# Reworked tail of the kernel: last column group of the second FFN matmul, its RMS norm, and the split residual add and output stores

A Trainium2 kernel in raw Bass, reviewed for correctness before it was run.

## The reference

~~~python
import math
import jax, jax.numpy as jnp
from jax import lax
import numpy as np
D_MODEL = 2048
BATCH = 1
SEQ = 256
DEPTH = 1
SB_HEADS = 4
SB_HEAD_DIM = 256
SB_WIDTH = SB_HEADS * SB_HEAD_DIM
Q_BLOCK = 128
K_BLOCK = 128
GM_GROUPS = 4
GM_CHUNK = 128
GM_WIDTH = 512
GM_GROUP_DIM = GM_WIDTH // GM_GROUPS
S5_WIDTH = 512
S5_GROUP_DIM = 16
S5_GROUPS = S5_WIDTH // S5_GROUP_DIM
S5_STATE = 64
S5_DT_MIN = 1e-3
S5_DT_MAX = 1e-1
N_BRANCH = 3
MEM_LEN = 256
X_HEADS = 4
X_HEAD_DIM = 128
X_WIDTH = X_HEADS * X_HEAD_DIM
FFN_HIDDEN = ((8 * D_MODEL + 3 * 256 - 1) // (3 * 256)) * 256
RMS_EPS = 1e-6
OFF_Q = SB_WIDTH
OFF_K = OFF_Q + SB_WIDTH
OFF_V = OFF_K + SB_WIDTH
OFF_GM = OFF_V + 2 * GM_WIDTH
OFF_S5 = OFF_GM + S5_WIDTH
N_IN = OFF_S5 + N_BRANCH * D_MODEL
kernel_name = "hybrid_sb_gmlp_s5_gated_block"
def rms_norm(x, gain):
    xf = x.astype(jnp.float32)
    y = xf * lax.rsqrt(jnp.mean(xf * xf, axis=-1, keepdims=True) + RMS_EPS)
    return (y * gain.astype(jnp.float32)).astype(x.dtype)
def stick_breaking_attention(q, k, v):
    b, h, s, dh = q.shape
    nb = s // Q_BLOCK
    scale = dh ** -0.5
    kb_idx = jnp.arange(K_BLOCK)
    u_strict = (kb_idx[:, None] > kb_idx[None, :]).astype(jnp.float32)
    outs = []
    for i in range(nb):
        klen = (i + 1) * Q_BLOCK
        nkb = klen // K_BLOCK
        qi = q[:, :, i * Q_BLOCK:(i + 1) * Q_BLOCK]
        ki = k[:, :, :klen]
        vi = v[:, :, :klen]
        z = jnp.einsum('bhqd,bhkd->bhqk', qi, ki, preferred_element_type=jnp.float32) * scale
        qpos = i * Q_BLOCK + jnp.arange(Q_BLOCK)
        mask = jnp.arange(klen)[None, :] < qpos[:, None]
        ls_neg = jax.nn.log_sigmoid(-z)
        log_1m = jnp.where(mask, ls_neg, 0.0).reshape(b, h, Q_BLOCK, nkb, K_BLOCK)
        local = jnp.einsum('bhqcj,js->bhqcs', log_1m, u_strict)
        blk = jnp.sum(log_1m, axis=-1)
        c_idx = jnp.arange(nkb)
        m_strict = (c_idx[:, None] > c_idx[None, :]).astype(jnp.float32)
        carry = jnp.einsum('bhqc,cd->bhqd', blk, m_strict)
        log_w = (z + ls_neg).reshape(b, h, Q_BLOCK, nkb, K_BLOCK) + local + carry[..., None]
        w = jnp.where(mask, jnp.exp(log_w.reshape(b, h, Q_BLOCK, klen)), 0.0)
        o = jnp.einsum('bhqk,bhkd->bhqd', w.astype(v.dtype), vi, preferred_element_type=jnp.float32)
        outs.append(o.astype(v.dtype))
    return jnp.concatenate(outs, axis=2)
def spatial_gating(uv, v_gain, w_s, b_s):
    u, v = jnp.split(uv, 2, axis=-1)
    v = rms_norm(v, v_gain)
    b, s, _ = v.shape
    vc = v.reshape(b, s // GM_CHUNK, GM_CHUNK, GM_GROUPS, GM_GROUP_DIM)
    causal = jnp.tril(jnp.ones((GM_CHUNK, GM_CHUNK), dtype=bool))
    w = jnp.where(causal[None], w_s, 0.0).astype(v.dtype)
    mixed = jnp.einsum('gts,bcsgd->bctgd', w, vc) + b_s.T.astype(v.dtype)[None, None, :, :, None]
    return u * mixed.reshape(b, s, GM_WIDTH)
def _ssm_combine(left, right):
    a1r, a1i, b1r, b1i = left
    a2r, a2i, b2r, b2i = right
    return (a2r * a1r - a2i * a1i,
            a2r * a1i + a2i * a1r,
            a2r * b1r - a2i * b1i + b2r,
            a2r * b1i + a2i * b1r + b2i)
def s5_layer(u, lam_re, lam_im, log_dt, b_re, b_im, c_re, c_im, d_skip, w_glu):
    bsz, s, _ = u.shape
    f32 = jnp.float32
    ug = u.reshape(bsz, s, S5_GROUPS, S5_GROUP_DIM).astype(f32)
    lr, li = lam_re.astype(f32), lam_im.astype(f32)
    dt = jnp.exp(log_dt.astype(f32))[:, None]
    mag = jnp.exp(lr * dt)
    a_re, a_im = mag * jnp.cos(li * dt), mag * jnp.sin(li * dt)
    den = lr * lr + li * li
    x_ = a_re - 1.0
    f_re = (x_ * lr + a_im * li) / den
    f_im = (a_im * lr - x_ * li) / den
    br, bi = b_re.astype(f32), b_im.astype(f32)
    bb_re = f_re[..., None] * br - f_im[..., None] * bi
    bb_im = f_re[..., None] * bi + f_im[..., None] * br
    bu_re = jnp.einsum('bsgc,gnc->bsgn', ug, bb_re)
    bu_im = jnp.einsum('bsgc,gnc->bsgn', ug, bb_im)
    shp = (1, s, S5_GROUPS, S5_STATE)
    ar = jnp.broadcast_to(a_re[None, None], shp)
    ai = jnp.broadcast_to(a_im[None, None], shp)
    _, _, x_re, x_im = lax.associative_scan(_ssm_combine, (ar, ai, bu_re, bu_im), axis=1)
    y = (jnp.einsum('bsgn,gcn->bsgc', x_re, c_re.astype(f32))
         - jnp.einsum('bsgn,gcn->bsgc', x_im, c_im.astype(f32))
         + d_skip.astype(f32).reshape(S5_GROUPS, S5_GROUP_DIM) * ug)
    y = jax.nn.gelu(y.reshape(bsz, s, S5_WIDTH)).astype(u.dtype)
    a, g = jnp.split(y @ w_glu, 2, axis=-1)
    return a * jax.nn.sigmoid(g)
def memory_cross_attention(h, mem_n, w_q, w_kv, w_o):
    b, s, _ = h.shape
    q = (h @ w_q).reshape(b, s, X_HEADS, X_HEAD_DIM)
    k, v = jnp.split(mem_n @ w_kv, 2, axis=-1)
    k = k.reshape(b, MEM_LEN, X_HEADS, X_HEAD_DIM)
    v = v.reshape(b, MEM_LEN, X_HEADS, X_HEAD_DIM)
    z = jnp.einsum('bshd,bmhd->bhsm', q, k, preferred_element_type=jnp.float32) * (X_HEAD_DIM ** -0.5)
    p = jax.nn.softmax(z, axis=-1).astype(v.dtype)
    o = jnp.einsum('bhsm,bmhd->bshd', p, v)
    return o.reshape(b, s, X_WIDTH) @ w_o
def setup_inputs(seed: int = 0) -> dict:
    key = jax.random.key(seed)
    ks = jax.random.split(key, 32)
    L, D = DEPTH, D_MODEL
    def nrm(k, shape, fan_in):
        return jax.random.normal(k, shape, jnp.float32) * (fan_in ** -0.5)
    def gain(k, shape):
        return 1.0 + 0.02 * jax.random.normal(k, shape, jnp.float32)
    n_idx = jnp.arange(S5_STATE, dtype=jnp.float32)
    return {
        "x": jax.random.normal(ks[0], (BATCH, SEQ, D), jnp.float32),
        "mem": jax.random.normal(ks[1], (BATCH, MEM_LEN, D), jnp.float32),
        "mix_pre_gain": gain(ks[2], (L, D)),
        "mix_post_gain": gain(ks[3], (L, D)),
        "w_in": nrm(ks[4], (L, D, N_IN), D),
        "gm_v_gain": gain(ks[5], (L, GM_WIDTH)),
        "gm_w_s": nrm(ks[6], (L, GM_GROUPS, GM_CHUNK, GM_CHUNK), GM_CHUNK),
        "gm_b_s": gain(ks[7], (L, GM_GROUPS, GM_CHUNK)),
        "s5_lam_re": -0.5 + 0.01 * jax.random.normal(ks[8], (L, S5_GROUPS, S5_STATE), jnp.float32),
        "s5_lam_im": jnp.pi * n_idx + 0.01 * jax.random.normal(ks[9], (L, S5_GROUPS, S5_STATE), jnp.float32),
        "s5_log_dt": jax.random.uniform(ks[10], (L, S5_GROUPS), jnp.float32,
                                        minval=math.log(S5_DT_MIN), maxval=math.log(S5_DT_MAX)),
        "s5_b_re": nrm(ks[11], (L, S5_GROUPS, S5_STATE, S5_GROUP_DIM), 2 * S5_GROUP_DIM),
        "s5_b_im": nrm(ks[12], (L, S5_GROUPS, S5_STATE, S5_GROUP_DIM), 2 * S5_GROUP_DIM),
        "s5_c_re": nrm(ks[13], (L, S5_GROUPS, S5_GROUP_DIM, S5_STATE), 2 * S5_STATE),
        "s5_c_im": nrm(ks[14], (L, S5_GROUPS, S5_GROUP_DIM, S5_STATE), 2 * S5_STATE),
        "s5_d": jax.random.normal(ks[15], (L, S5_WIDTH), jnp.float32),
        "s5_w_glu": nrm(ks[16], (L, S5_WIDTH, 2 * S5_WIDTH), S5_WIDTH),
        "w_br_a": nrm(ks[17], (L, SB_WIDTH, D), SB_WIDTH),
        "w_br_b": nrm(ks[18], (L, GM_WIDTH, D), GM_WIDTH),
        "w_br_c": nrm(ks[19], (L, S5_WIDTH, D), S5_WIDTH),
        "w_out": nrm(ks[20], (L, D, D), D),
        "xattn_pre_gain": gain(ks[21], (L, D)),
        "xattn_post_gain": gain(ks[22], (L, D)),
        "mem_gain": gain(ks[23], (L, D)),
        "w_xq": nrm(ks[24], (L, D, X_WIDTH), D),
        "w_xkv": nrm(ks[25], (L, D, 2 * X_WIDTH), D),
        "w_xo": nrm(ks[26], (L, X_WIDTH, D), X_WIDTH),
        "ffn_pre_gain": gain(ks[27], (L, D)),
        "ffn_post_gain": gain(ks[28], (L, D)),
        "w_ffn_in": nrm(ks[29], (L, D, 2 * FFN_HIDDEN), D),
        "w_ffn_out": nrm(ks[30], (L, FFN_HIDDEN, D), FFN_HIDDEN),
    }
def reference(x, mem, mix_pre_gain, mix_post_gain, w_in, gm_v_gain, gm_w_s, gm_b_s,
              s5_lam_re, s5_lam_im, s5_log_dt, s5_b_re, s5_b_im, s5_c_re, s5_c_im, s5_d,
              s5_w_glu, w_br_a, w_br_b, w_br_c, w_out, xattn_pre_gain, xattn_post_gain,
              mem_gain, w_xq, w_xkv, w_xo, ffn_pre_gain, ffn_post_gain, w_ffn_in, w_ffn_out):
    b, s, d = x.shape
    for l in range(DEPTH):
        h = rms_norm(x, mix_pre_gain[l])
        proj = h @ w_in[l]
        q, k, v, gm_uv, s5_u, gates = jnp.split(proj, [OFF_Q, OFF_K, OFF_V, OFF_GM, OFF_S5], axis=-1)
        to_heads = lambda t: t.reshape(b, s, SB_HEADS, SB_HEAD_DIM).transpose(0, 2, 1, 3)
        y_a = stick_breaking_attention(to_heads(q), to_heads(k), to_heads(v))
        y_a = y_a.transpose(0, 2, 1, 3).reshape(b, s, SB_WIDTH) @ w_br_a[l]
        y_b = spatial_gating(jax.nn.gelu(gm_uv), gm_v_gain[l], gm_w_s[l], gm_b_s[l]) @ w_br_b[l]
        y_c = s5_layer(s5_u, s5_lam_re[l], s5_lam_im[l], s5_log_dt[l], s5_b_re[l], s5_b_im[l],
                       s5_c_re[l], s5_c_im[l], s5_d[l], s5_w_glu[l]) @ w_br_c[l]
        g = jax.nn.sigmoid(gates).reshape(b, s, N_BRANCH, d)
        merged = g[:, :, 0] * y_a + g[:, :, 1] * y_b + g[:, :, 2] * y_c
        x = x + rms_norm(merged @ w_out[l], mix_post_gain[l])
        h = rms_norm(x, xattn_pre_gain[l])
        m = rms_norm(mem, mem_gain[l])
        x = x + rms_norm(memory_cross_attention(h, m, w_xq[l], w_xkv[l], w_xo[l]), xattn_post_gain[l])
        h = rms_norm(x, ffn_pre_gain[l])
        gt, up = jnp.split(h @ w_ffn_in[l], 2, axis=-1)
        x = x + rms_norm((jax.nn.silu(gt) * up) @ w_ffn_out[l], ffn_post_gain[l])
    return x
_drawn_inputs = setup_inputs
def setup_inputs(seed=0):
    import zlib
    import numpy as np
    out = dict(_drawn_inputs(seed))
    spreads = {}
    factors = {'mix_pre_gain': 2.837,
     'mix_post_gain': 3.756,
     'gm_v_gain': 8.0,
     'gm_b_s': 6.261,
     's5_lam_re': 64.0,
     's5_lam_im': 33.648,
     's5_log_dt': 34.648,
     's5_b_re': 46.504,
     's5_b_im': 46.784,
     's5_c_re': 46.2,
     's5_c_im': 47.792,
     'xattn_pre_gain': 4.467,
     'xattn_post_gain': 13.451,
     'mem_gain': 3.202,
     'ffn_pre_gain': 11.316,
     'ffn_post_gain': 21.761}
    for name, (base, spread) in spreads.items():
        noise = np.random.default_rng([zlib.crc32(name.encode()), seed]).standard_normal(out[name].shape)
        drawn = base * np.exp(spread * noise) if base else spread * noise
        out[name] = __import__('jax').numpy.asarray(drawn.astype(out[name].dtype))
    for name, factor in factors.items():
        out[name] = (out[name] * factor).astype(out[name].dtype)
    return out
~~~

## The kernel before

This version passed the check below.

Parts that the change does not touch are left out, as marked.

~~~python
from contextlib import ExitStack
import math
import concourse.bass as bass
from concourse import mybir
F32 = mybir.dt.float32
F32R = mybir.dt.float32r
BF16 = mybir.dt.bfloat16
ACT = mybir.ActivationFunctionType
ALU = mybir.AluOpType
AX = mybir.AxisListType
P = 128
HALVES = 2
SEQ = P * HALVES
D = 2048
NC = 512
KT = D // P
UK = 2
RING = 4
CU = KT // UK
HEADS, HDIM = 4, 256
GROUPS, GCHUNK = 4, 128
S5_PAIRS, S5_TILES = 16, 4
STATE, GCH = 64, 16
XHEADS, XDIM = 4, 128
FFN = 5632
OFF_GATES = 3072 + 1024 + 512
OFF_S5 = 3072 + 1024
EPS = 1e-6
U_S5, U_PRE, U_PROJ, U_MID, U_GLU, U_GATE = 0, 8, 32, 96, 104, 108
U_BR, U_OUT, U_MK, U_XQ, U_MV = 172, 204, 236, 244, 252
U_XO, U_FI, U_FO, U_END = 260, 268, 444, 532
G_S5, G_PRE, G_PROJ, G_MID, G_GLU, G_GATE, G_BR, G_OUT, G_MK, G_XQ, G_MV, G_XO, G_FI, G_FO = (
    0, 1, 4, 12, 13, 15, 23, 35, 39, 40, 41, 42, 46, 68)
T_GLU, T_BR, T_X1, T_X2, T_FFN = 0, 2, 10, 18, 26
N_X, N_GM, N_Y1, N_MEM, N_X1, N_Y2, N_X2, N_Y3 = range(8)
C_MIX, C_XAT, C_MEM, C_FFN, C_LRE, C_LIM, C_LDT, C_D, C_BS, C_END = 0, 16, 32, 48, 64, 80, 96, 112, 116, 120
TWO_PI = 2 * math.pi
PI_A = 6.28125
PI_B = 0.0019350051879882812
PI_C = TWO_PI - PI_A - PI_B
ROUND = 1.5 * 2 ** 23
PI_MAX = 3.1415925
class Chain:
    def __init__(self, engine, sem):
        self.engine, self.sem, self.count, self.offset = engine, sem, 0, 0
    def enter(self, reg, first, per):
        self.entered, self.per = self.count, per
        self.offset = (reg - first) * per if first else reg * per
    def leave(self, n):
        assert self.count - self.entered == self.per, (self.count - self.entered, self.per)
        self.count, self.offset = self.entered + n * self.per, 0
    def link(self, instruction):
        instruction.then_inc(self.sem, 1)
        self.count += 1
        self.engine.wait_ge(self.sem, self.offset + self.count)
def trunk(nc, units, x, x_t, mem, mem_t, columns, gm_ws_t, s5_b_t, s5_c_t, gm_v_gain,
          mix_post_gain, xattn_post_gain, ffn_post_gain, out):
    with ExitStack() as ctx:
        base = (nc.sbuf_base + 31) // 32 * 32
        KB = 1024
        def at(name, kb, shape, dt=F32):
            return nc.alloc_sbuf_tensor_at(name, [P] + shape, dt, offset=base + int(kb * KB))
        def ps(name, shape):
            return ctx.enter_context(nc.psum_tensor(name, shape, F32))
        def sem(name):
            return ctx.enter_context(nc.semaphore(name))
# ... lines 67 to 162 left out
        tr = ps("tr", [P, 2, NC])
        def bank(b, h):
            return acc[:, h] if b == 0 else tr[:, h] if b == 3 else side[:, 2 * (b - 1) + h]
        w_landed = [sem(f"w_landed{i}") for i in range(RING)]
# ... lines 167 to 185 left out
        gm_gelu, yc_ready = sem("gm_gelu"), sem("yc_ready")
        qkv_staged, qk_turned, qT_ready, kT_ready, z_done, z_ready, l_ready = (
            sem("qkv_staged"), sem("qk_turned"), sem("qT_ready"), sem("kT_ready"), sem("z_done"),
            sem("z_ready"), sem("l_ready"))
        sp_ready, tail_done, lw_ready, w_exp, wz_ready, ya_done, ya_hi, ya_lo = (
            sem("sp_ready"), sem("tail_done"), sem("lw_ready"), sem("w_exp"), sem("wz_ready"),
            sem("ya_done"), sem("ya_hi"), sem("ya_lo"))
        ws_landed, wsT_ready, mixed_done, yb_ready, yb_turned, yb_hi, yb_lo = (
            sem("ws_landed"), sem("wsT_ready"), sem("mixed_done"), sem("yb_ready"),
            sem("yb_turned"), sem("yb_hi"), sem("yb_lo"))
        mg_ready, xres_landed, gain_landed, mq_landed, m_raw_landed, mq_squared = (
            sem("mg_ready"), sem("xres_landed"), sem("gain_landed"), sem("mq_landed"), sem("m_raw_landed"),
            sem("mq_squared"))
        squared, x1_ready, x2_ready = sem("squared"), sem("x1_ready"), sem("x2_ready")
        k_turned, kx_ready, q_turned, qx_ready = sem("k_turned"), sem("kx_ready"), sem("q_turned"), sem("qx_ready")
        xz_done, xmax_ready, xexp_done, xp_ready, p_turned, pT_ready, xo_done, xo_hi, xo_lo = (
            sem("xz_done"), sem("xmax_ready"), sem("xexp_done"), sem("xp_ready"), sem("p_turned"),
            sem("pT_ready"), sem("xo_done"), sem("xo_hi"), sem("xo_lo"))
        y3_scaled, out_ready, out1_ready, out_landed = (
            sem("y3_scaled"), sem("out_ready"), sem("out1_ready"), sem("out_landed"))
        block = ctx.enter_context(nc.Block())
        x_v = x[0].rearrange("(h p) d -> p h d", p=P)
        mem_v = mem[0].rearrange("(h p) d -> p h d", p=P)
        out_v = out[0].rearrange("(h p) d -> p h d", p=P)
        @block.sync
        def _(sp_):
            def load(u, slot):
                if not isinstance(u, int) or u >= RING:
                    sp_.wait_ge(lo_ready, u - (RING - 1))
                src = units[u] if isinstance(u, int) else units[bass.ds(u, 1)].rearrange("o p n -> (o p) n")
                sp_.dma_start(raw[:, slot].rearrange("p a b -> p (a b)"), src).then_inc(w_landed[slot], 16)
            def load_x_turned(j):
                ks = slice(UK * j, UK * (j + 1))
                sp_.dma_start(x_raw[:, ks], x_t[:, ks]).then_inc(xT_landed[j], 16)
            def load_x(n):
                sp_.dma_start(x_tok[:, :, n * NC:(n + 1) * NC], x_v[:, :, n * NC:(n + 1) * NC]).then_inc(x_landed[n], 16)
            for j in range(RING):
                load_x_turned(j)
                load(j, j)
            for j in range(RING, CU):
                load_x_turned(j)
            for j in range(RING, CU):
                load(j, j % RING)
                load_x(j - RING)
            with sp_.Fori(CU // RING, U_END // RING) as i:
                for slot in range(RING):
                    load(i * RING + slot, slot)
            for h in range(HALVES):
                sp_.wait_ge(out_ready, h + 1)
                sp_.dma_start(out_v[:, h, 0:NC], xres[:, h, 0:NC]).then_inc(out_landed, 16)
            for n in range(1, 4):
                sp_.wait_ge(out_ready, n + 2)
                sp_.wait_ge(out1_ready, n)
                sp_.dma_start(out_v[:, :, n * NC:(n + 1) * NC], xres[:, :, n * NC:(n + 1) * NC]).then_inc(out_landed, 16)
            sp_.wait_ge(out_landed, 16 * 5)
        @block.gpsimd
        def _(pool):
            own = Chain(pool, pool_own)
            g = nc.gpsimd
            g.memset(warm[:], 0.0).then_inc(warm_ready, 1)
            g.memset(halfpi[:], math.pi / 2).then_inc(const_ready, 1)
            own.link(g.memset(ident[:], 0.0))
            g.affine_select(out=ident[:], in_=ident[:], compare_op=ALU.not_equal, fill=1.0, base=0,
                            pattern=[[-1, P]], channel_multiplier=1).then_inc(const_ready, 1)
            own.link(g.memset(ones[:], 1.0))
            g.affine_select(out=lt[:], in_=ones[:], compare_op=ALU.is_gt, fill=0.0, base=0,
                            pattern=[[1, P]], channel_multiplier=-1).then_inc(const_ready, 1)
            g.affine_select(out=gt[:], in_=ones[:], compare_op=ALU.is_gt, fill=0.0, base=0,
                            pattern=[[-1, P]], channel_multiplier=1).then_inc(const_ready, 1)
            g.affine_select(out=le[:], in_=ones[:], compare_op=ALU.is_ge, fill=0.0, base=0,
                            pattern=[[1, P]], channel_multiplier=-1).then_inc(const_ready, 1)
            g.dma_start(B_all[:], s5_b_t).then_inc(b_landed, 16)
            g.dma_start(C_all[:], s5_c_t).then_inc(c_landed, 16)
            pool.wait_ge(prm_sin, 2)
            own.link(g.memset(cosT[:, :, 0:1], 1.0))
            own.link(g.memset(sinT[:, :, 0:1], 0.0))
            for k in range(7):
                L = 1 << k
# ... lines 264 to 280 left out
            for h in range(HALVES):
                pool.wait_ge(acc_taken[h], G_S5 + 1)
            pool.wait_ge(b_landed, 16)
            stage_s5(0)
            with pool.Fori(1, S5_TILES) as i:
                pool.wait_ge(s5_turned, i)
                pool.wait_ge(s5_bu, i)
                stage_s5(i)
            def stage_head(i):
# ... lines 290 to 294 left out
            for h in range(HALVES):
                pool.wait_ge(acc_taken[h], G_MID)
            pool.wait_ge(gT_ready, 4)
            stage_head(0)
            load_ws(0)
            with pool.Fori(1, HEADS) as i:
                pool.wait_ge(ya_done, i)
                stage_head(i)
                pool.wait_ge(wsT_ready, i)
                load_ws(i)
            pool.wait_ge(yb_lo, 4)
            pool.wait_ge(ya_lo, 4)
            g.dma_start(xres[:], x_v).then_inc(xres_landed, 16)
            pool.wait_ge(mg_ready, 4)
            g.dma_start(m_raw[:], mem_t).then_inc(m_raw_landed, 16)
            g.dma_start(mq[:], mem_v).then_inc(mq_landed, 16)
            g.dma_start(post_gain[:], mix_post_gain[0:1].to_broadcast([P, D])).then_inc(gain_landed, 16)
            for h in range(HALVES):
                pool.wait_ge(acc_taken[h], G_OUT + 4)
            g.dma_start(post_gain[:], xattn_post_gain[0:1].to_broadcast([P, D])).then_inc(gain_landed, 16)
            pool.wait_ge(unit_used, U_FO)
            g.dma_start(post_gain3[:], ffn_post_gain[0:1].to_broadcast([P, D])).then_inc(gain_landed, 16)
            for n in range(1, 4):
                pool.wait_ge(y3_scaled, n)
                q = slice(n * NC, (n + 1) * NC)
                g.tensor_tensor(xres[:, 1, q], xres[:, 1, q], yg3[:, 1, q], ALU.add).then_inc(out1_ready, 1)
        @block.scalar
        def _(act):
            own = Chain(act, act_own)
            a_ = nc.scalar
            def r_of(n, h):
                return rstd[:, n, h:h + 1]
            def split(ub, qb, j):
                u = ub + j
                if isinstance(u, int) and u >= U_END:
                    return
                act.wait_ge(w_landed[j % RING], (qb + j // RING + 1) * 16)
                if not isinstance(u, int) or u >= RING:
                    act.wait_ge(unit_used, u - (RING - 1))
                a_.activation(w_hi[:, j % RING], raw[:, j % RING], ACT.Copy).then_inc(hi_ready, 1)
            def wait_acc(h, g, u_last):
                if h == 0:
                    act.wait_ge(acc0_full, g + 1)
                else:
                    act.wait_ge(unit_used, u_last + 1)
            def take(g, u_last, dst, func, norm=None, b=0):
                for h in range(HALVES):
                    wait_acc(h, g, u_last)
                    src = bank(b, h)
                    d = dst(h)
                    if len(d.shape) == 3:
                        src = src.rearrange("p (b c) -> p b c", c=P)
                    a_.activation(d, src, func, scale=r_of(norm, h) if norm is not None else 1.0).then_inc(acc_taken[h], 1)
            def square(g, u_last, n, col, before, b=0):
                for h in range(HALVES):
                    wait_acc(h, g, u_last)
                    a_.activation(junk[:], bank(b, h), ACT.Square,
                                  accum_out=ss[:, n % 4, h, bass.ds(col, 1)]).then_inc(squared, 1)
                    act.wait_ge(squared, before + (h + 1))
            def square_quarter(n, quarter, before):
                for h in range(HALVES):
                    a_.activation(junk[:], xres[:, h, quarter * NC:(quarter + 1) * NC], ACT.Square,
                                  accum_out=ss[:, n % 4, h, quarter:quarter + 1]).then_inc(squared, 1)
                    act.wait_ge(squared, before + h + 1)
            def turn_hi_parts(t, dst, k0, gain=None):
                for b in range(2):
                    act.wait_ge(turned, t + b + 1)
# ... lines 362 to 368 left out
                    last.then_inc(turn_hi, 1)
            def root(n, k):
                act.wait_ge(inv_ready, k + 1)
                a_.activation(rstd[:, n], inv[:, n], ACT.Sqrt).then_inc(rstd_ready, 1)
            def preload(k, func):
                a_.activation(scrap[:, k:k + 1], halfpi[:], func)
# ... lines 375 to 388 left out
            for j in range(CU):
# ... lines 390 to 393 left out
                if 1 <= j < 5:
                    act.wait_ge(x_landed[j - 1], 16)
                    for h in range(HALVES):
                        a_.activation(junk[:], x_tok[:, h, (j - 1) * NC:j * NC], ACT.Square,
                                      accum_out=ss[:, N_X % 4, h, j - 1:j]).then_inc(x_squared, 1)
                        act.wait_ge(x_squared, 2 * j - 1 + h)
                if j == 5:
# ... lines 401 to 407 left out
                if j == 7:
                    act.wait_ge(rstd_ready, 1)
                    take(G_S5, U_S5 + j, lambda h: s5u[:, :, h, :], ACT.Copy, N_X)
                split(U_S5, 0, j + RING)
# ... lines 412 to 421 left out
            with act.Fori(0, 4) as i:
                ub, qb = i * 16 + U_PROJ, i * 4 + U_PROJ // RING
                for j in range(16):
                    if j == 0:
                        act.wait_ge(s5_turned, i + 1)
                        a_.activation(uT[:], side[:, 0, 0:SEQ], ACT.Copy).then_inc(s5_uT, 1)
                    if j % CU == CU - 1:
                        c = j // CU
                        take(i * 2 + (G_PROJ + c), ub + j,
                             lambda h: proj[:, bass.ds(i * 8 + 4 * c, 4), h, :], ACT.Copy, N_X)
                    if j == 15:
                        act.wait_ge(s5_ysb, i + 1)
                        a_.activation(g_sb[:], y_sb[:], ACT.Gelu_apprx_tanh).then_inc(s5_gelu, 1)
                        act.wait_ge(s5_gelu, i + 1)
                        a_.activation(gT_hi[:, bass.ds(i, 1)].rearrange("p k t -> p (k t)"), g_sb[:], ACT.Copy).then_inc(gT_hi_ready, 1)
                    split(ub, qb, j + RING)
            def gelu_step(j):
# ... lines 439 to 493 left out
            for n in range(4):
                for j in range(CU):
# ... lines 496 to 501 left out
                    if j == 5:
                        act.wait_ge(mq_landed, 16)
                        q = slice(n * NC, (n + 1) * NC)
                        own.link(a_.activation(junk[:], mq[:, 0, q], ACT.Square, accum_out=ss[:, N_MEM % 4, 0, n:n + 1]))
                        a_.activation(junk[:], mq[:, 1, q], ACT.Square, accum_out=ss[:, N_MEM % 4, 1, n:n + 1]).then_inc(mq_squared, 1)
                        act.wait_ge(mq_squared, n + 1)
                    if j == 7:
                        square(G_OUT + n, U_OUT + CU * n + j, N_Y1, n, 2 * n + 2, n % 2)
                    split(U_OUT, U_OUT // RING, CU * n + j + RING)
            for j in range(CU):
# ... lines 512 to 517 left out
                if j == 7:
                    act.wait_ge(rstd_ready, 4)
                    take(G_MK, U_MK + j, lambda h: k_tok[:, h].rearrange("p a b -> p (a b)"), ACT.Copy, N_MEM)
                split(U_MK, U_MK // RING, j + RING)
            for j in range(CU):
# ... lines 523 to 526 left out
                if j == 2:
                    act.wait_ge(k_turned, 1)
                    a_.activation(kxT[:, 0:2].rearrange("p a b -> p (a b)"), side[:, 0], ACT.Copy).then_inc(kx_ready, 1)
                if j == 5:
                    root(N_X1, 4)
                if j == 7:
                    act.wait_ge(rstd_ready, 5)
                    take(G_XQ, U_XQ + j, lambda h: q_tok[:, h].rearrange("p a b -> p (a b)"), ACT.Copy, N_X1, 2)
                split(U_XQ, U_XQ // RING, j + RING)
# ... lines 536 to 542 left out
            for j in range(CU):
                if j == 0:
                    act.wait_ge(q_turned, 1)
                    a_.activation(qxT[:, 0:2].rearrange("p a b -> p (a b)"), side[:, 0], ACT.Copy).then_inc(qx_ready, 1)
                if j == 3:
                    act.wait_ge(xmax_ready, 1)
# ... lines 549 to 553 left out
                if j == 6:
                    for hd in range(2):
                        act.wait_ge(p_turned, hd + 1)
                        a_.activation(pT[:, hd].rearrange("p a b -> p (a b)"), side[:, hd], ACT.Copy).then_inc(pT_ready, 1)
                if j == 7:
                    take(G_MV, U_MV + j, lambda h: v_tok[:, h].rearrange("p a b -> p (a b)"), ACT.Copy, N_MEM)
                    for b in range(2):
                        act.wait_ge(xo_done, b + 1)
                        a_.activation(oT_hi[:, 2 * b:2 * b + 2].rearrange("p a b -> p (a b)"), tr[:, b], ACT.Copy).then_inc(xo_hi, 1)
                split(U_MV, U_MV // RING, j + RING)
            for j in range(8):
# ... lines 565 to 570 left out
            turn_hi_parts(T_X2 + 2, xT_hi, 4, C_FFN)
            def ffn_in(i, first):
                ub, qb = i * 16 + U_FI, i * 4 + U_FI // RING
                for j in range(16):
# ... lines 575 to 579 left out
                        root(N_X2, 6)
                    if not first and j == 3:
                        turn_hi_parts(i * 2 + (T_FFN - 2), hT_hi, i * 4 - 4)
                    if j == 7:
                        if first:
                            act.wait_ge(rstd_ready, 7)
                        for h in range(HALVES):
                            wait_acc(h, i * 2 + G_FI, ub + j)
                            a_.activation(silu_g[:, h], acc[:, h], ACT.Silu, scale=r_of(N_X2, h)).then_inc(acc_taken[h], 1)
                    split(ub, qb, j + RING)
            ffn_in(0, True)
            with act.Fori(1, 11) as i:
                ffn_in(i, False)
            preload(3, ACT.Sqrt)
            for n in range(4):
                for j in range(22 * n, 22 * n + 22):
                    if j == 2:
                        turn_hi_parts(T_FFN + 20, hT_hi, 40)
                    if j == 22 * n + 21:
                        square(G_FO + n, U_FO + j, N_Y3, n, 34 + 2 * n, n % 2)
                    split(U_FO, U_FO // RING, j + RING)
            root(N_Y3, 7)
            act.wait_ge(rstd_ready, 8)
            for n in range(1, 4):
                act.wait_ge(acc_taken[1], G_FO + (n + 1))
                q = slice(n * NC, (n + 1) * NC)
                a_.activation(yg3[:, 1, q], yg3[:, 1, q], ACT.Copy, scale=r_of(N_Y3, 1)).then_inc(y3_scaled, 1)
        @block.vector
        def _(dve):
            own = Chain(dve, dve_own)
            v_ = nc.vector
            def split(ub, j):
                u = ub + j
                if isinstance(u, int) and u >= U_END:
                    return
                s = j % RING
                dve.wait_ge(hi_ready, u + 1)
                v_.tensor_tensor(w_lo[:, s], raw[:, s], w_hi[:, s].bitcast(F32), ALU.subtract).then_inc(lo_ready, 1)
            def wait_acc(h, g, u_last):
                if h == 0:
                    dve.wait_ge(acc0_full, g + 1)
                else:
                    dve.wait_ge(unit_used, u_last + 1)
            def turn_lo_parts(t, dst_hi, dst_lo, k0, gain=None, k0_gain=None):
                for b in range(2):
                    dve.wait_ge(turn_hi, t + b + 1)
# ... lines 626 to 637 left out
            def inverse(n, width, squares):
                if squares:
                    dve.wait_ge(squared, squares)
                parts = 1 if n == N_GM else 4
                own.link(v_.tensor_reduce(inv[:, n], ss[:, n % 4, :, 0:parts], AX.X, ALU.add))
                own.link(v_.tensor_scalar(inv[:, n], inv[:, n], 1.0 / width, EPS, ALU.mult, ALU.add))
                v_.reciprocal(inv[:, n], inv[:, n]).then_inc(inv_ready, 1)
            def gained(sq, dst, gain, col, b=0, norm=None):
                for h in range(HALVES):
                    dve.wait_ge(squared, sq + h)
                    if norm is not None and h == 1:
                        inverse(norm, D, 0)
                    v_.tensor_tensor(dst[:, h, bass.ds(col, NC)], bank(b, h), gain[:, bass.ds(col, NC)],
                                     ALU.mult).then_inc(acc_taken[h], 1)
            def residual(n, src, norm, ready, g_end):
                for h in range(HALVES):
                    if n == 3:
                        dve.wait_ge(acc_taken[h], g_end)
                    q = slice(n * NC, (n + 1) * NC)
                    last = v_.scalar_tensor_tensor(xres[:, h, q], src[:, h, q], rstd[:, norm, h:h + 1],
# ... lines 658 to 869 left out
            def branches(i, before):
                ub = i * 8 + U_BR
                for j in range(8):
# ... lines 873 to 876 left out
                    if j in (3, 5, 7):
                        br = (j - 3) // 2
                        for h in range(HALVES):
# ... lines 880 to 883 left out
                            if br == 0:
                                v_.tensor_tensor(mg[:, h], bank(br, h), gate, ALU.mult).then_inc(acc_taken[h], 1)
                            else:
                                v_.tensor_tensor(mt[:], bank(br, h), gate, ALU.mult).then_inc(acc_taken[h], 1)
                                dve.wait_ge(acc_taken[h], i * 3 + (G_BR + br + 1))
                                last = v_.tensor_tensor(mg[:, h], mg[:, h], mt[:], ALU.add)
                                if br == 2 and h == 1:
# ... lines 891 to 912 left out
            for j in range(CU):
                if j == 0:
                    dve.wait_ge(rstd_ready, 3)
                    dve.wait_ge(xres_landed, 16)
                if 1 <= j < 5:
# ... lines 918 to 933 left out
            MX, NB, SUM, INV = range(4)
            for j in range(CU):
# ... lines 936 to 938 left out
                if j == 2:
                    dve.wait_ge(xz_done, 1)
                    own.link(v_.tensor_reduce(xsm[:, MX], side[:].rearrange("p a (h m) -> p (a h) m", h=2), AX.X, ALU.max))
                    v_.tensor_scalar(xsm[:, NB], xsm[:, MX], -(XDIM ** -0.5), None, ALU.mult).then_inc(xmax_ready, 1)
                if j in (4, 5):
                    for hd in (0, 1) if j == 4 else (2, 3):
# ... lines 945 to 959 left out
            for j in range(8):
# ... lines 961 to 964 left out
                if j == 7:
                    dve.wait_ge(rstd_ready, 6)
                    residual(0, yg, N_Y2, x2_ready, G_XO + 4)
                    residual(1, yg, N_Y2, x2_ready, G_XO + 4)
# ... lines 969 to 971 left out
            turn_lo_parts(T_X2 + 2, xT_hi, xT_lo, 4, C_FFN)
            def ffn_in(i, first):
                ub = i * 16 + U_FI
                for j in range(16):
# ... lines 976 to 982 left out
                        turn_lo_parts(i * 2 + (T_FFN - 2), hT_hi, hT_lo, i * 4 - 4)
                    if j == 15:
                        if first:
                            dve.wait_ge(rstd_ready, 7)
                        for h in range(HALVES):
                            wait_acc(h, i * 2 + (G_FI + 1), ub + j)
                            dve.wait_ge(acc_taken[h], i * 2 + (G_FI + 1))
                            last = v_.scalar_tensor_tensor(hb[:, h], bank(1, h), rstd[:, N_X2, h:h + 1], silu_g[:, h],
                                                           ALU.mult, ALU.mult)
                            last.then_inc(acc_taken[h], 1)
                    split(ub, j + RING)
            ffn_in(0, True)
            with dve.Fori(1, 11) as i:
                ffn_in(i, False)
            for n in range(4):
                for j in range(22 * n, 22 * n + 22):
                    if j == 2:
                        turn_lo_parts(T_FFN + 20, hT_hi, hT_lo, 40)
                    if j == 22 * n + 21:
                        if n == 0:
                            dve.wait_ge(gain_landed, 48)
                        gained(35 + 2 * n, yg3, post_gain3, n * NC, n % 2, N_Y3 if n == 3 else None)
                    split(U_FO, j + RING)
            dve.wait_ge(rstd_ready, 8)
            for n in range(4):
                for h in range(HALVES if n == 0 else 1):
                    if n == 3:
                        dve.wait_ge(acc_taken[h], G_FO + 4)
                    q = slice(n * NC, (n + 1) * NC)
                    v_.scalar_tensor_tensor(xres[:, h, q], yg3[:, h, q], rstd[:, N_Y3, h:h + 1],
                                            xres[:, h, q], ALU.mult, ALU.add).then_inc(out_ready, 1)
        @block.tensor
        def _(pe):
            def chunk(ub, j0, g, units, hi, lo, side_step=None, first=True, last=True, k0=0, b=0, lag=1):
                for j in range(units):
                    s = (j0 + j) % RING
                    pe.wait_ge(lo_ready, ub + (j0 + j + 1))
                    for h in range(HALVES):
                        if first and j == 0 and lag:
                            pe.wait_ge(acc_taken[h], g + (1 - lag))
                        tok = slice(h * P, (h + 1) * P)
                        for k in range(UK):
                            kt = k0 + UK * j + k
                            begin, end = first and j == 0 and k == 0, last and j == units - 1 and k == UK - 1
                            pe.matmul(bank(b, h), hi[:, kt, tok], w_hi[:, s, k], start=begin, stop=False)
                            pe.matmul(bank(b, h), hi[:, kt, tok], w_lo[:, s, k], start=False, stop=False)
                            mm = pe.matmul(bank(b, h), lo[:, kt, tok], w_hi[:, s, k], start=False, stop=end)
                        if h == 0 and last and j == units - 1:
                            mm.then_inc(acc0_full, 1)
                    mm.then_inc(unit_used, 1)
                    if side_step is not None:
                        side_step(j0 + j)
# ... lines 1035 to 1051 left out
            with pe.Fori(0, 4) as i:
                def s5_step(j):
# ... lines 1054 to 1058 left out
                    if j == 2:
                        pe.wait_ge(s5_uT, i + 1)
                        for r in range(2):
                            for q in range(4):
                                rws = slice(32 * q, 32 * q + 32)
                                mm = pe.matmul(side[:, q, r * SEQ:(r + 1) * SEQ], B_st[rws, r], uT[rws, :], start=True, stop=True)
                        mm.then_inc(s5_bu, 1)
                    if j == 15:
                        pe.wait_ge(s5_x, i + 1)
                        for r, part in enumerate((m1, v_im)):
                            for q in range(4):
                                rws = slice(32 * q, 32 * q + 32)
                                mm = pe.matmul(tr[rws, 1, 0:SEQ], Cp[:, r, rws], part[:, q], start=(r == 0), stop=(r == 1))
                        mm.then_inc(s5_y, 1)
                for c in range(2):
                    chunk(i * 16 + U_PROJ, CU * c, i * 2 + (G_PROJ + c), CU, xT_hi, xT_lo, s5_step)
# ... lines 1075 to 1078 left out
            with pe.Fori(0, 4) as i:
                def head_step(j):
# ... lines 1081 to 1087 left out
                    if j == 3:
# ... lines 1089 to 1092 left out
                        for dc in range(2):
                            mm = pe.matmul(side[:, 2, SEQ:SEQ + P], kT[:, dc, P:], qT[:, dc, P:], start=(dc == 0), stop=(dc == 1))
                        mm.then_inc(z_done, 1)
                    if j == 5:
                        pe.wait_ge(wsT_ready, i + 1)
                        for c in range(2):
                            mm = pe.matmul(side[:, 1, c * P:(1 + c) * P], wsT[:],
                                           proj[:, bass.ds(i + 28, 1), c].rearrange("p o c -> p (o c)"), start=True, stop=True)
                        mm.then_inc(mixed_done, 1)
                    if j == 7:
                        pe.wait_ge(sp_ready, i + 1)
# ... lines 1104 to 1111 left out
                    if j == 12:
                        pe.wait_ge(wz_ready, i + 1)
                        for dc in range(2):
                            pe.matmul(side[:, 2, dc * SEQ:(dc + 1) * SEQ], v_st[:, dc, 0], wz[:, 0:SEQ], start=True, stop=False)
                            mm = pe.matmul(side[:, 2, dc * SEQ + P:(dc + 1) * SEQ], v_st[:, dc, 1], wz[:, SEQ:], start=False, stop=True)
                        mm.then_inc(ya_done, 1)
                for c in range(2):
                    chunk(i * 16 + U_GATE, CU * c, i * 2 + (G_GATE + c), CU, xT_hi, xT_lo, head_step, b=3 * c, lag=2)
            def branches(i, before):
                def step(j):
# ... lines 1122 to 1124 left out
                    if j == 2 and not before:
                        for h in range(HALVES):
                            pe.wait_ge(acc_taken[h], G_BR)
                        turn(T_GLU, yc[:])
                ub = i * 8 + U_BR
# ... lines 1130 to 1163 left out
            def k_step(j):
                if j == 1:
                    for h in range(HALVES):
                        pe.wait_ge(acc_taken[h], G_MK + 1)
                    heads_turned(k_tok, k_turned)
            for n in range(4):
                pe.wait_ge(turn_lo, T_X1 + 2 * n + 2)
                chunk(U_XQ, 2 * n, G_XQ, 2, xT_hi, xT_lo, k_step, first=(n == 0), last=(n == 3), k0=4 * n, b=2, lag=2)
            def soft_step(j):
                if j == 0:
                    for h in range(HALVES):
                        pe.wait_ge(acc_taken[h], G_XQ + 1)
                    pe.wait_ge(kx_ready, 2)
                    heads_turned(q_tok, q_turned)
                if j == 2:
                    pe.wait_ge(qx_ready, 2)
                    for hd in range(XHEADS):
                        for h in range(HALVES):
                            mm = pe.matmul(side[:, hd, h * SEQ:(h + 1) * SEQ], qxT[:, hd, h * P:(h + 1) * P], kxT[:, hd], start=True, stop=True)
                    mm.then_inc(xz_done, 1)
                if j == 6:
                    for hd in range(XHEADS):
# ... lines 1186 to 1193 left out
            for pair in range(2):
                for m in range(2):
                    pe.wait_ge(acc_taken[m], G_MV + 1)
                    for b in range(2):
                        mm = pe.matmul(tr[:, b, pair * SEQ:(pair + 1) * SEQ], v_tok[:, m, 2 * b + pair], pT[:, 2 * b + pair, m],
                                       start=(m == 0), stop=(m == 1))
                        if pair == 1 and m == 1:
                            mm.then_inc(xo_done, 1)
            for k in range(2):
                pe.wait_ge(xo_lo, k + 1)
# ... lines 1204 to 1211 left out
            for n in range(4):
                pe.wait_ge(turn_lo, T_X2 + 2 * n + 2)
                chunk(U_FI, 2 * n, G_FI, 2, xT_hi, xT_lo, first=(n == 0), last=(n == 3), k0=4 * n)
                if n < 2:
                    x2_turn(n + 2)
            def ffn_in(i, first):
                def step(j):
                    if j == 2:
                        for h in range(HALVES):
                            pe.wait_ge(acc_taken[h], i * 2 + G_FI)
                        turn(i * 2 + (T_FFN - 2), hb[:])
                if not first:
                    chunk(i * 16 + U_FI, 0, i * 2 + G_FI, CU, xT_hi, xT_lo, step, lag=2)
                chunk(i * 16 + U_FI, CU, i * 2 + (G_FI + 1), CU, xT_hi, xT_lo, b=1, lag=2)
            ffn_in(0, True)
            with pe.Fori(1, 11) as i:
                ffn_in(i, False)
            def last_step(j):
                if j == 1:
                    for h in range(HALVES):
                        pe.wait_ge(acc_taken[h], G_FO)
                    turn(T_FFN + 20, hb[:])
            pe.wait_ge(turn_lo, T_FFN + 20)
            for n in range(4):
                chunk(U_FO, 22 * n, G_FO + n, 20, hT_hi, hT_lo, last_step, last=False, b=n % 2, lag=2)
                if n == 0:
                    pe.wait_ge(turn_lo, T_FFN + 22)
                chunk(U_FO, 22 * n + 20, G_FO + n, 2, hT_hi, hT_lo, first=False, k0=20 * UK, b=n % 2)
def kernel(**inputs):
    import numpy as _np
    import concourse.bacc as _bacc
    from concourse import mybir as _mybir
    from concourse.bass_utils import run_bass_kernel_spmd as _run
    x = {name: _np.asarray(a) for name, a in inputs.items()}
    def column_chunk(w, col, k0=0, k1=None):
        part = w[0, k0 * P:None if k1 is None else k1 * P, col:col + NC]
        return part.reshape(-1, UK, P, NC).transpose(0, 2, 1, 3).reshape(-1, P, UK * NC)
    w_in = x["w_in"]
    gate = [column_chunk(w_in, OFF_GATES + c * NC) for c in range(12)]
    order = [column_chunk(w_in, OFF_S5), gate[8], gate[9], gate[10]]
    order += [column_chunk(w_in, c * NC) for c in range(8)]
    order += [gate[11]] + [column_chunk(x["s5_w_glu"], c * NC) for c in range(2)] + gate[:8]
    for i in range(4):
        order += [column_chunk(x[name], i * NC) for name in ("w_br_a", "w_br_b", "w_br_c")]
    order += [column_chunk(x["w_out"], i * NC) for i in range(4)]
    order += [column_chunk(x["w_xkv"], 0), column_chunk(x["w_xq"], 0), column_chunk(x["w_xkv"], NC)]
# ... lines 1258 to 1288 left out
    for name, a in laid.items():
        a = _np.ascontiguousarray(a)
        arrays[f"in_{name}"] = a
        args.append(nc.dram_tensor(f"in_{name}", a.shape, _mybir.dt.from_np(a.dtype), kind="ExternalInput").ap())
    args.append(nc.dram_tensor("out_0", (1, SEQ, D), F32, kind="ExternalOutput").ap())
# ... lines 1294 to 1297 left out
~~~

## The change

The change shortens the serial tail after the last weight unit. The final four weight units stay resident in the ring, so the tensor engine finishes the first token half completely, then the second, and the first half can be normalised and stored while the second still multiplies. Three quarters of the squared sum are reduced ahead of time into `inv`. After the last quarter only one `Square`, one `Sqrt` with that partial sum as its bias, and a reciprocal remain per half for the RMS factor. The residual is then added by the vector engine alone in five pieces, each stored as soon as it is ready.

~~~diff
--- before.py
+++ after.py
@@ -33,8 +33,9 @@
     0, 1, 4, 12, 13, 15, 23, 35, 39, 40, 41, 42, 46, 68)
 T_GLU, T_BR, T_X1, T_X2, T_FFN = 0, 2, 10, 18, 26
 N_X, N_GM, N_Y1, N_MEM, N_X1, N_Y2, N_X2, N_Y3 = range(8)
 C_MIX, C_XAT, C_MEM, C_FFN, C_LRE, C_LIM, C_LDT, C_D, C_BS, C_END = 0, 16, 32, 48, 64, 80, 96, 112, 116, 120
+OUT_PARTS = ((0, 0, 1024), (0, 1024, 2048), (1, 0, 1024), (1, 1024, 1536), (1, 1536, 2048))
 TWO_PI = 2 * math.pi
 PI_A = 6.28125
 PI_B = 0.0019350051879882812
 PI_C = TWO_PI - PI_A - PI_B
@@ -200,10 +201,9 @@
         k_turned, kx_ready, q_turned, qx_ready = sem("k_turned"), sem("kx_ready"), sem("q_turned"), sem("qx_ready")
         xz_done, xmax_ready, xexp_done, xp_ready, p_turned, pT_ready, xo_done, xo_hi, xo_lo = (
             sem("xz_done"), sem("xmax_ready"), sem("xexp_done"), sem("xp_ready"), sem("p_turned"),
             sem("pT_ready"), sem("xo_done"), sem("xo_hi"), sem("xo_lo"))
-        y3_scaled, out_ready, out1_ready, out_landed = (
-            sem("y3_scaled"), sem("out_ready"), sem("out1_ready"), sem("out_landed"))
+        y3_part, y3_std, out_ready, out_landed = sem("y3_part"), sem("y3_std"), sem("out_ready"), sem("out_landed")
         block = ctx.enter_context(nc.Block())
         x_v = x[0].rearrange("(h p) d -> p h d", p=P)
         mem_v = mem[0].rearrange("(h p) d -> p h d", p=P)
         out_v = out[0].rearrange("(h p) d -> p h d", p=P)
@@ -229,16 +229,12 @@
                 load_x(j - RING)
             with sp_.Fori(CU // RING, U_END // RING) as i:
                 for slot in range(RING):
                     load(i * RING + slot, slot)
-            for h in range(HALVES):
-                sp_.wait_ge(out_ready, h + 1)
-                sp_.dma_start(out_v[:, h, 0:NC], xres[:, h, 0:NC]).then_inc(out_landed, 16)
-            for n in range(1, 4):
-                sp_.wait_ge(out_ready, n + 2)
-                sp_.wait_ge(out1_ready, n)
-                sp_.dma_start(out_v[:, :, n * NC:(n + 1) * NC], xres[:, :, n * NC:(n + 1) * NC]).then_inc(out_landed, 16)
-            sp_.wait_ge(out_landed, 16 * 5)
+            for k, (h, c0, c1) in enumerate(OUT_PARTS):
+                sp_.wait_ge(out_ready, k + 1)
+                sp_.dma_start(out_v[:, h, c0:c1], xres[:, h, c0:c1]).then_inc(out_landed, 16)
+            sp_.wait_ge(out_landed, 16 * len(OUT_PARTS))
         @block.gpsimd
         def _(pool):
             own = Chain(pool, pool_own)
             g = nc.gpsimd
@@ -313,12 +309,8 @@
                 pool.wait_ge(acc_taken[h], G_OUT + 4)
             g.dma_start(post_gain[:], xattn_post_gain[0:1].to_broadcast([P, D])).then_inc(gain_landed, 16)
             pool.wait_ge(unit_used, U_FO)
             g.dma_start(post_gain3[:], ffn_post_gain[0:1].to_broadcast([P, D])).then_inc(gain_landed, 16)
-            for n in range(1, 4):
-                pool.wait_ge(y3_scaled, n)
-                q = slice(n * NC, (n + 1) * NC)
-                g.tensor_tensor(xres[:, 1, q], xres[:, 1, q], yg3[:, 1, q], ALU.add).then_inc(out1_ready, 1)
         @block.scalar
         def _(act):
             own = Chain(act, act_own)
             a_ = nc.scalar
@@ -594,17 +586,18 @@
             for n in range(4):
                 for j in range(22 * n, 22 * n + 22):
                     if j == 2:
                         turn_hi_parts(T_FFN + 20, hT_hi, 40)
-                    if j == 22 * n + 21:
+                    if j == 22 * n + 21 and n < 3:
                         square(G_FO + n, U_FO + j, N_Y3, n, 34 + 2 * n, n % 2)
                     split(U_FO, U_FO // RING, j + RING)
-            root(N_Y3, 7)
-            act.wait_ge(rstd_ready, 8)
-            for n in range(1, 4):
-                act.wait_ge(acc_taken[1], G_FO + (n + 1))
-                q = slice(n * NC, (n + 1) * NC)
-                a_.activation(yg3[:, 1, q], yg3[:, 1, q], ACT.Copy, scale=r_of(N_Y3, 1)).then_inc(y3_scaled, 1)
+            act.wait_ge(y3_part, 1)
+            for h in range(HALVES):
+                wait_acc(h, G_FO + 3, U_END - 1)
+                a_.activation(junk[:], bank(1, h), ACT.Square, accum_out=ss[:, N_Y3 % 4, h, 3:4]).then_inc(squared, 1)
+                act.wait_ge(squared, 41 + h)
+                a_.activation(rstd[:, N_Y3, h:h + 1], ss[:, N_Y3 % 4, h, 3:4], ACT.Sqrt, scale=1.0 / D,
+                              bias=inv[:, N_Y3, h:h + 1]).then_inc(y3_std, 1)
         @block.vector
         def _(dve):
             own = Chain(dve, dve_own)
             v_ = nc.vector
@@ -997,21 +990,25 @@
             for n in range(4):
                 for j in range(22 * n, 22 * n + 22):
                     if j == 2:
                         turn_lo_parts(T_FFN + 20, hT_hi, hT_lo, 40)
-                    if j == 22 * n + 21:
+                    if j == 22 * n + 21 and n < 3:
                         if n == 0:
                             dve.wait_ge(gain_landed, 48)
-                        gained(35 + 2 * n, yg3, post_gain3, n * NC, n % 2, N_Y3 if n == 3 else None)
+                        gained(35 + 2 * n, yg3, post_gain3, n * NC, n % 2)
+                    if j == 70:
+                        own.link(v_.tensor_reduce(inv[:, N_Y3], ss[:, N_Y3 % 4, :, 0:3], AX.X, ALU.add))
+                        v_.tensor_scalar(inv[:, N_Y3], inv[:, N_Y3], 1.0 / D, EPS, ALU.mult, ALU.add).then_inc(y3_part, 1)
                     split(U_FO, j + RING)
-            dve.wait_ge(rstd_ready, 8)
-            for n in range(4):
-                for h in range(HALVES if n == 0 else 1):
-                    if n == 3:
-                        dve.wait_ge(acc_taken[h], G_FO + 4)
-                    q = slice(n * NC, (n + 1) * NC)
-                    v_.scalar_tensor_tensor(xres[:, h, q], yg3[:, h, q], rstd[:, N_Y3, h:h + 1],
-                                            xres[:, h, q], ALU.mult, ALU.add).then_inc(out_ready, 1)
+            for h in range(HALVES):
+                dve.wait_ge(squared, 41 + h)
+                own.link(v_.tensor_tensor(yg3[:, h, 3 * NC:], bank(1, h), post_gain3[:, 3 * NC:], ALU.mult))
+                dve.wait_ge(y3_std, h + 1)
+                own.link(v_.reciprocal(rstd[:, N_Y3, h:h + 1], rstd[:, N_Y3, h:h + 1]))
+                for half, c0, c1 in OUT_PARTS:
+                    if half == h:
+                        v_.scalar_tensor_tensor(xres[:, h, c0:c1], yg3[:, h, c0:c1], rstd[:, N_Y3, h:h + 1],
+                                                xres[:, h, c0:c1], ALU.mult, ALU.add).then_inc(out_ready, 1)
         @block.tensor
         def _(pe):
             def chunk(ub, j0, g, units, hi, lo, side_step=None, first=True, last=True, k0=0, b=0, lag=1):
                 for j in range(units):
@@ -1232,12 +1229,29 @@
                         pe.wait_ge(acc_taken[h], G_FO)
                     turn(T_FFN + 20, hb[:])
             pe.wait_ge(turn_lo, T_FFN + 20)
             for n in range(4):
-                chunk(U_FO, 22 * n, G_FO + n, 20, hT_hi, hT_lo, last_step, last=False, b=n % 2, lag=2)
+                units_in_order = 18 if n == 3 else 20
+                chunk(U_FO, 22 * n, G_FO + n, units_in_order, hT_hi, hT_lo, last_step, last=False, b=n % 2, lag=2)
                 if n == 0:
                     pe.wait_ge(turn_lo, T_FFN + 22)
-                chunk(U_FO, 22 * n + 20, G_FO + n, 2, hT_hi, hT_lo, first=False, k0=20 * UK, b=n % 2)
+                if n < 3:
+                    chunk(U_FO, 22 * n + 20, G_FO + n, 2, hT_hi, hT_lo, first=False, k0=20 * UK, b=n % 2)
+            for h in range(HALVES):
+                tok = slice(h * P, (h + 1) * P)
+                for j in range(18, 22):
+                    s = (66 + j) % RING
+                    if h == 0:
+                        pe.wait_ge(lo_ready, U_FO + 66 + j + 1)
+                    for k in range(UK):
+                        kt = UK * j + k
+                        pe.matmul(bank(1, h), hT_hi[:, kt, tok], w_hi[:, s, k], start=False, stop=False)
+                        pe.matmul(bank(1, h), hT_hi[:, kt, tok], w_lo[:, s, k], start=False, stop=False)
+                        mm = pe.matmul(bank(1, h), hT_lo[:, kt, tok], w_hi[:, s, k], start=False, stop=(j == 21 and k == 1))
+                    if h == 1:
+                        mm.then_inc(unit_used, 1)
+                    elif j == 21:
+                        mm.then_inc(acc0_full, 1)
 def kernel(**inputs):
     import numpy as _np
     import concourse.bacc as _bacc
     from concourse import mybir as _mybir
~~~

## The check

The check is the build for the chip, then a run in the instruction-level simulator with its race detector on. The run must end, and the outputs must be finite and agree with the reference within bounds. The ways it can end:

A. it passes
B. a data race: two accesses to the same memory (SBUF, PSUM or DRAM) that nothing orders, a PSUM bank conflict among them
C. a semaphore race: a wait that different increments can meet, or an increment or clear that is not ordered with a wait and can change what the wait sees
D. deadlock or hang: instructions wait on each other for ever, whether the build finds the cycle, the simulator stops, or the run times out
E. NaN or inf turns up in an output or on the way
F. wrong values: finite, but they differ from the reference by more than the check allows
G. a read of memory that was never written or still holds another tile's data, or an access out of bounds
H. the build refuses the kernel: no space, an operand or instruction that the hardware rules do not allow, or a check of the builder such as low-precision accumulation
I. the chip stops the program with an error

## The review, before the run

**Ring slots and weight order (highest risk).** For n = 3 the ordered chunk covers units 66..83 and the tail covers 84..87.
- Slots `(66 + j) % RING` for j = 18..21 are 0..3, all different, and match the ring because U_FO = 444 is a multiple of 4.
- Half 1 reads the slots again after half 0. Nothing refills them, since `split` returns at `u >= U_END` and the load loop ends at 531.
- The split of unit 531 waits `unit_used >= 528`. The 18-unit chunk brings the count to 444 + 84 = 528, so withholding increments during half 0 starves nobody.
- The tail waits `lo_ready` up to 444 + 66 + 22 = 532, which the split of unit 531 supplies.
- `kt = UK * j + k` runs over 36..43 after 0..35, so all 44 K tiles are used once. The last `hT` parts were awaited at n = 0.

**Matmul flags and counts.** `start` is set only in the chunk's first matmul per half. `stop` falls at j = 21, k = 1 for each half. `acc0_full` gets one increment, giving 72 for `G_FO + 3`. `unit_used` gets four in half 1, giving 532, which equals `U_END - 1 + 1`.

**PSUM.** `bank(1, h)` is `side[:, h]`, 512 fp32 values, one bank per half. The tensor engine writes `side[:, 1]` while ScalarE and VectorE handle `side[:, 0]`. Within a bank, ScalarE reads first and VectorE follows on `dve.wait_ge(squared, 41 + h)`. The bank's earlier user, n = 1, is released by the chunk's `acc_taken >= 70` wait.

**`squared`.** Groups n = 0..2 take it from 34 to 40. The tail raises it to 41 and 42, which matches both engines' waits. ScalarE waits for its own accumulator write before `Sqrt` reads it.

**Partial sum.** At j = 70 VectorE has already waited `squared >= 40` in `gained` for n = 2, so columns 0:3 of `ss` are complete. Column 3 still holds the memory norm's old value and is not read. The reduce is linked before `tensor_scalar`, and ScalarE waits `y3_part`.

**Numerics.** `Sqrt(ss3 / D + (sum / D + EPS))` followed by the reciprocal is the same RMS factor. EPS enters once.

**`rstd`.** ScalarE writes one column and increments `y3_std`. VectorE waits `h + 1`, inverts in place, links, then uses it. ScalarE's write of column 1 may overlap VectorE's use of column 0, but they are separate four-byte words per partition.

**`yg3` and `xres`.** The fourth quarter of `yg3` is linked before it is read. The first three quarters precede the linked reduce on the same in-order engine; the old tail already relied on that ordering for half 0. `xres` is now written while half 1 still multiplies, but it holds the live residual throughout the FFN, so it cannot share bytes with `hT` or the ring. Its earlier readers lie behind the FFN dependencies.

**Stores.** `OUT_PARTS` is sorted by half, so VectorE's five `out_ready` increments come in the order the sync engine waits for them. Columns 0..2048 are covered once per half. Five stores give 80 on `out_landed`.

**Removed waits.** No wait remains for `rstd_ready` 8 or `acc_taken` `G_FO + 4`. `y3_scaled` and `out1_ready` are gone from all users, and GpSimd no longer touches `xres` in the tail. The semaphore total is unchanged.

**Build rules.** The bias is a [P, 1] operand with an immediate scale, which the Trainium skill's ScalarE page allows. The multiply takes only one PSUM input, within the limit on the PSUM page.

**Least trust.** The two-half tail on the tensor engine, with delayed `unit_used` increments, would hang if any split needed more than 528. None does. Next is the neighbouring-word access to `rstd`, harmless under exact byte tracking.

Chances: A 93%, B 2.5%, C 1%, D 1%, E 0.3%, F 1%, G 0.5%, H 0.5%, I 0.2%.

Forecast: A.

## The result

The version passed the check. It also gave the right result on a Trainium2 chip.

## An earlier try

An earlier version of this change failed with a data race:

~~~text
PsumBankConflict: PSUM bank conflict (core 0): Activation READ(side) and the earlier DVE READ(side) both use PSUM bank 2, partitions 0-31, and nothing orders them: the earlier instruction is DVE instruction #1044 and engine Activation is only synchronized with DVE instructions through #1043. Two engines may not access one 2048-byte PSUM bank within the same 32-partition quadrant at the same time, reads included and whether or not their bytes overlap (here partitions 0-127 on DVE and 0-127 on Activation): the bank is one single-ported RAM per partition and the hardware does not arbitrate. On trn2 the NEFF runs to completion and NRT reports TRAINIUM_NC_ERROR_TYPE_PSUM_COLLISION (NRT_EXEC_COMPLETED_WITH_ERR, code 1004), a colliding read can return corrupted data and a colliding Activation or DVE write is mostly dropped; measured for every pairing of a PE write, an Activation read or write and a DVE read or write in one block, clean across quadrants and across banks. Order the two with a semaphore wait, or put them on different banks. (neuron-cc's scheduler fences such pairs, in a pass concourse does not run; Tile serializes the accesses to each PSUM bank.)
[cut]
~~~

From that version to this one:

~~~diff
--- before.py
+++ after.py
@@ -994,19 +994,19 @@
                     if j == 22 * n + 21 and n < 3:
                         if n == 0:
                             dve.wait_ge(gain_landed, 48)
                         gained(35 + 2 * n, yg3, post_gain3, n * NC, n % 2)
                     if j == 70:
                         own.link(v_.tensor_reduce(inv[:, N_Y3], ss[:, N_Y3 % 4, :, 0:3], AX.X, ALU.add))
                         v_.tensor_scalar(inv[:, N_Y3], inv[:, N_Y3], 1.0 / D, EPS, ALU.mult, ALU.add).then_inc(y3_part, 1)
                     split(U_FO, j + RING)
             for h in range(HALVES):
-                wait_acc(h, G_FO + 3, U_END - 1)
+                dve.wait_ge(squared, 41 + h)
                 own.link(v_.tensor_tensor(yg3[:, h, 3 * NC:], bank(1, h), post_gain3[:, 3 * NC:], ALU.mult))
                 dve.wait_ge(y3_std, h + 1)
                 own.link(v_.reciprocal(rstd[:, N_Y3, h:h + 1], rstd[:, N_Y3, h:h + 1]))
                 for half, c0, c1 in OUT_PARTS:
                     if half == h:
                         v_.scalar_tensor_tensor(xres[:, h, c0:c1], yg3[:, h, c0:c1], rstd[:, N_Y3, h:h + 1],
                                                 xres[:, h, c0:c1], ALU.mult, ALU.add).then_inc(out_ready, 1)
         @block.tensor
         def _(pe):
~~~

## Which parts matter

Each of these was run through the same check:

- the change without its part at lines 1001 to 1239 (from `if j == 22 * n + 21:`) of the kernel before: deadlocked ("DeadlockException: Deadlock detected! / simulate(): machine quiescent with 15 timeline(s) still parked — deadlock: /   core 0 I-1972: parked on SemWait { wait: SyncWait { sync_type: semaphore, id: 202, ant_name: Some("y3_part"), wait_mode: sem_ge_imm, wait_value: Some(1), wait_reg: None }, receive_overhead_ns: 4 }")

## Why

**PSUM bank of the last quarter.** This place is decided by a run. `bank(1, h)` is `side[:, h]`, and in the tail two engines read it: ScalarE for the `ACT.Square`, VectorE for the multiply by `post_gain3`. In the earlier try VectorE waited on `wait_acc(h, G_FO + 3, U_END - 1)`, the same condition on which ScalarE starts. Each engine was ordered after the tensor engine and neither after the other. The simulator stopped on "Activation READ(side) and the earlier DVE READ(side)" in PSUM bank 2. Neither access was a write, and that did not help.

The diff from that try to this version is one line: `dve.wait_ge(squared, 41 + h)`. ScalarE's `Square` raises `squared` on completion, so VectorE's read starts after it. The wait also still covers the matmuls, because `Square` itself waited for them.

**The value 41 + h.** Group n takes `squared` from 34 + 2n to 36 + 2n, and the tail guard `n < 3` leaves it at 40. The two tail squares make it 41 and 42. With 40 + h, VectorE's half 0 would already be released by group 2 and would no longer follow the tail square (not run).

**The partial sum and its signal.** ScalarE waits `y3_part` once, after all its splits. The only increment is VectorE's `tensor_scalar` at j = 70. VectorE's own multiply for n = 3 comes after its split loop, so at j = 70 it needs nothing from ScalarE's tail. In the run that kept the old lines 1001 to 1239, the `y3_part` increment was absent, and the run deadlocked with an instruction parked on `y3_part`, value 1. That is a wait with no producer. By the code, the old VectorE `gained` call for n = 3 would then also wait for a square that stands behind ScalarE's wait. At j = 70 the sum takes columns 0:3, which are complete because `gained` for n = 2 waited `squared` up to 40.

**Reordered matmuls.** The ordered chunk stops after 66 + 18 = 84 units of this matmul, so `unit_used` reaches 444 + 84 = 528. The split of unit 531 waits for exactly 531 − 3 = 528. One unit fewer in order would leave `unit_used` at 527, and the last split would wait for increments that come after the tensor engine's own wait for that split (not run).

Half 0 increments `acc0_full` once, to 72, and leaves `unit_used` alone. Half 1 adds four, to 532, which is what ScalarE's `wait_acc(1, ...)` asks for. Had half 0 incremented `unit_used`, ScalarE could have read `side[:, 1]` while its sum was still open (not run). The four slots stay intact for the second pass because no unit follows 531.

**Accumulation.** `start` is set only by the chunk's first matmul in each half's bank. The halves lie in different banks, so finishing them one after the other disturbs neither sum.

**Norm and stores.** `Sqrt` of `ss / D` plus the bias `inv`, followed by `reciprocal`, is the same factor as before, with `EPS` once. `OUT_PARTS` is ordered by half, like the five VectorE adds, so wait k + 1 matches part k. Five stores bring `out_landed` to 80.

**Not settled.** No run leaves out the tensor engine's reordering alone, so its safety rests on the counts above and on the pass. The addresses of `xres`, `rstd` and `yg3` are in lines left out. That they do not overlap live data is supported by the clean race check and the correct output, not by printed addresses. No times are shown for either version.

## On a chip

This version was also run on a Trainium2 chip and gave the right result, so the pass is confirmed there, though how many executes were made is not shown. The PSUM page of the Trainium skill says the hardware does not arbitrate a bank and that a read near the edge of a collision can go wrong without an error, so a clean chip run alone would be weaker evidence than the ordering wait in the code.

## The review in hindsight

The forecast was right. The step that decided it was "Within a bank, ScalarE reads first and VectorE follows on `dve.wait_ge(squared, 41 + h)`": it closes the very conflict that stopped the earlier try, whose only difference is that wait. The count from 40 to 41 and 42 made the step sound.

The chances put a data race first among the failures, at 2.5%, but the text put least trust in the tensor engine's delayed `unit_used`, which the counts had already closed, and treated the two readers of `side` in one sentence, without saying that two plain reads of one bank are themselves a conflict. One step was loose: that the earlier readers of `xres` "lie behind the FFN dependencies" was stated with no line quoted, although the new tail can write half 0 of `xres` while the tensor engine is still running.

## What to carry to other kernels

When two engines read the same PSUM bank in the same 32-partition quadrant after a matmul, a wait on the matmul in each is not enough: one reader must wait for the other, even though neither writes. When a tail is rewritten, check that each added wait has an increment that can run before it, and recount the semaphore from the last loop trip. When matmuls are reordered across ring slots, compute the smallest count that the last refill waits for and confirm that it is reached before any increment is held back.
